# A change to a kernel

A Trainium2 kernel in Tile for eight cores. Each change is traced through the code before it is run; then its result is given, and at the end why.

## The inputs

From the reference program:

~~~python
D_MODEL = 1024
BATCH = 1
SEQ = 2048
DEPTH = 1
N_MIXERS = 4
EPS = 1e-6
D_FF = 4 * D_MODEL
A_CHUNK = 128
A_GROUPS = 8
A_WIDTH = D_MODEL
A_GDIM = A_WIDTH // A_GROUPS
B_WIDTH = D_MODEL
B_KSIZE = 3
C_WINDOWS = (2, 4, 8, 16)
C_GROUPS = len(C_WINDOWS)
C_GDIM = D_MODEL // C_GROUPS
D_HEADS = 16
D_LAT = 128
D_VDIM = D_MODEL // D_HEADS
D_IDX_HEADS = 8
D_IDX_DIM = 64
D_TOPK_MAX = 256
D_QBLOCK = 128
D_SPLITS = (D_HEADS * D_LAT,
            D_HEADS * D_LAT + D_LAT,
            D_HEADS * D_LAT + D_LAT + D_IDX_HEADS * D_IDX_DIM,
            D_HEADS * D_LAT + D_LAT + D_IDX_HEADS * D_IDX_DIM + D_IDX_DIM)
D_IN_COLS = D_SPLITS[-1] + D_IDX_HEADS
kernel_name = "hybrid_interleaved_sgu_conv_pool_dsa"
_drawn_inputs = setup_float32
def setup_float32(seed: int = 0) -> dict:
    key = jax.random.key(0)
    ks = iter(jax.random.split(key, 32))
    nA, nB, nC, nD = _type_counts()
    f32 = jnp.float32
    def nrm(shape, scale):
        return jax.random.normal(next(ks), shape, f32) * scale
    def gain(shape):
        return 1.0 + 0.02 * jax.random.normal(next(ks), shape, f32)
    return {
        "x": jax.random.normal(next(ks), (BATCH, SEQ, D_MODEL), f32),
        "norm_mix_g": gain((DEPTH, D_MODEL)),
        "norm_mlp_g": gain((DEPTH, D_MODEL)),
        "final_g": gain((D_MODEL,)),
        "a_w_in": nrm((nA, D_MODEL, 2 * A_WIDTH), D_MODEL ** -0.5),
        "a_v_g": gain((nA, A_WIDTH)),
        "a_w_s": nrm((nA, A_GROUPS, A_CHUNK, A_CHUNK), A_CHUNK ** -0.5),
        "a_b_s": gain((nA, A_GROUPS, A_CHUNK)),
        "a_w_out": nrm((nA, A_WIDTH, D_MODEL), A_WIDTH ** -0.5),
        "b_w_in": nrm((nB, D_MODEL, 3 * B_WIDTH), D_MODEL ** -0.5),
        "b_conv_w": nrm((nB, B_KSIZE, 1, B_WIDTH), B_KSIZE ** -0.5),
        "b_w_out": nrm((nB, B_WIDTH, D_MODEL), B_WIDTH ** -0.5),
        "c_w_in": nrm((nC, D_MODEL, D_MODEL), D_MODEL ** -0.5),
        "c_w_grp": nrm((nC, C_GROUPS, C_GDIM, C_GDIM), C_GDIM ** -0.5),
        "c_scale": gain((nC, D_MODEL)),
        "d_w_in": nrm((nD, D_MODEL, D_IN_COLS), D_MODEL ** -0.5),
        "d_kv_g": gain((nD, D_LAT)),
        "d_w_uv": nrm((nD, D_HEADS, D_LAT, D_VDIM), D_LAT ** -0.5),
        "d_w_out": nrm((nD, D_HEADS * D_VDIM, D_MODEL), (D_HEADS * D_VDIM) ** -0.5),
        "mlp_w1": nrm((DEPTH, D_MODEL, D_FF), D_MODEL ** -0.5),
        "mlp_w2": nrm((DEPTH, D_FF, D_MODEL), D_FF ** -0.5),
    }
def setup_float32(seed=0):
    import zlib
    import numpy as np
    out = dict(_drawn_inputs(seed))
    spreads = {}
    factors = {'norm_mix_g': 3.306,
     'norm_mlp_g': 12.53,
     'final_g': 9.009,
     'a_v_g': 26.976,
     'a_b_s': 18.958}
    for name, (base, spread) in spreads.items():
        noise = np.random.default_rng([zlib.crc32(name.encode()), seed]).standard_normal(out[name].shape)
        drawn = base * np.exp(spread * noise) if base else spread * noise
        out[name] = __import__('jax').numpy.asarray(drawn.astype(out[name].dtype))
    for name, factor in factors.items():
        out[name] = (out[name] * factor).astype(out[name].dtype)
    return out
def setup_inputs():
    return {k: jnp.asarray(v).astype(jnp.bfloat16) for k, v in setup_float32(0).items()}
~~~

## The kernel

This version passes the check below.

~~~python
from concourse import mybir, bass
from concourse.libnrt import PhysicalAddress, get_dma_mask_from_physical, logical_to_physical_core_id
from concourse.masks import make_identity
BF = mybir.dt.bfloat16
F32 = mybir.dt.float32
F32R = mybir.dt.float32r
ACT = mybir.ActivationFunctionType
ALU = mybir.AluOpType
EPS = 1e-6
ENG = mybir.EngineType
N_ARMS = 128
PIECES = [(0, 64, 2), (64, 32, 4), (96, 32, 4)]
def input_shard_spec():
    return {"x": (None, ("core_a", "core_b", "hbm"), None)}
def kernel(tc, ins, outs):
    nc = tc.nc
    x = ins["x"][0]
    w_in = ins["a_w_in"][0]
    w_s = ins["a_w_s"][0]
    w_out = ins["a_w_out"][0]
    w1 = ins["mlp_w1"][0]
    w2 = ins["mlp_w2"][0]
    out = outs[0][0]
    pid = nc.sync.partition_id()
    with (
        tc.sbuf_pool(name="w", bufs=22) as wp,
        tc.sbuf_pool(name="c", bufs=1) as cp,
        tc.sbuf_pool(name="a", bufs=1) as ap,
        tc.psum_pool(name="ps", bufs=1) as pp,
    ):
        def mm_ps():
            return pp.tile([128, 512], F32, name="mm", tag="bank", bufs=8)
        def tr_ps(n=4):
            return pp.tile([128, n, 128], BF, name="tr", tag="bank", bufs=8)
        small = cp.tile([8, 128], BF, name="small")
        small2 = cp.tile([128, 128], BF, name="small2")
        nc.gpsimd.dma_start(out=small[:], in_=ins["norm_mix_g"][0].rearrange("(k p) -> k p", p=128))
        w_in_r = w_in.rearrange("(k p) c -> p k c", p=128)
        vblk, ublk, oblk, w1blk, w2blk = [], [], [], [], []
        for b in range(4):
            vblk.append(wp.tile([128, 2, 1024], BF, name="wblk"))
        def load_v(e, k, c=slice(0, 1024)):
            e.dma_start(out=vblk[k // 2][:, k % 2, c], in_=w_in_r[:, k, 1024 + c.start:1024 + c.stop])
        H = [slice(0, 512), slice(512, 1024)]
        xTra = ap.tile([128, 8, 2, 128], BF, name="xTr")
        xTr = [xTra[:, :, t, :] for t in range(2)]
        fgp = {}
        ws = cp.tile([128, 8, 128], BF, name="ws", tag="ws")
        wsT = cp.tile([128, 8, 128], BF, name="wsT")
        bB = cp.tile([128, 8, 128], BF, name="bB")
        sq1 = ap.tile([128, 8, 2, 128], BF, name="sq1", tag="uT")
        def sq_x2(k):
            nc.scalar.activation(sq1[:, k:k + 2, :, :], xTra[:, k:k + 2, :, :], ACT.Square, scale=1.0 / 32.0)
        def load_xT(k):
            nc.sync.dma_start_transpose(out=xTra[:, k:k + 2, :, :].rearrange("c k t n -> c k (t n)"), in_=x[:, 128 * k:128 * k + 256])
        with tc.manual_schedule(engines={ENG.SP, ENG.Activation}):
            load_xT(0)
            load_v(nc.scalar, 0, H[0])
            load_v(nc.scalar, 0, H[1])
            load_v(nc.sync, 1)
            load_xT(2)
            nc.scalar.preload_act_table(ACT.Gelu_apprx_tanh)
            sq_x2(0)
            load_v(nc.scalar, 2)
            load_v(nc.sync, 3)
            load_xT(4)
            load_v(nc.sync, 4)
            load_v(nc.sync, 5)
            load_xT(6)
            for k in range(6, 8):
                load_v(nc.sync, k)
            for i in range(4):
                t_ = wp.tile([128, 8, 256], BF, name="wblk")
                for k in ((slice(0, 4), slice(4, 8)) if i == 0 else (slice(0, 8),)):
                    nc.sync.dma_start(out=t_[:, k, :], in_=w_in_r[:, k, i * 256:(i + 1) * 256])
                ublk.append(t_)
                if i == 2:
                    nc.sync.dma_start(out=bB[:], in_=ins["a_b_s"][0].partition_broadcast(128))
                if i == 1:
                    nc.sync.dma_start_transpose(out=ws[:].rearrange("s g t -> s (g t)").unsqueeze(1), in_=w_s.rearrange("g t s -> (g t) s"))
            w_out_r = w_out.rearrange("(k p) c -> p k c", p=128)
            for b in range(4):
                t_ = wp.tile([128, 2, 1024], BF, name="wblk")
                for i in range(2 if b == 3 else 1):
                    n = 1 if b == 3 else 2
                    nc.sync.dma_start(out=t_[:, i:i + n, :], in_=w_out_r[:, 2 * b + i:2 * b + i + n, :])
                oblk.append(t_)
            w1_r = w1.rearrange("(k p) c -> p k c", p=128)
            for b in range(16):
                t_ = wp.tile([128, 8, 256], BF, name="wblk")
                nc.sync.dma_start(out=t_[:], in_=w1_r[:, :, b * 256:(b + 1) * 256])
                w1blk.append(t_)
        fg = cp.tile([128, 1024], BF, name="fg")
        fgp[2] = cp.tile([128, 512], BF, name="fgp2", tag="ws")
        fgp[4] = cp.tile([128, 256], BF, name="fgp4")
        warm = cp.tile([128, 512], BF, name="warm")
        nc.vector.memset(warm[:], 0.0)
        nc.vector.memset(small2[:], 0.0)
        ident = cp.tile([128, 128], BF, name="ident")
        make_identity(nc, ident[:])
        triu = cp.tile([128, 128], BF, name="triu")
        nc.gpsimd.memset(triu[:], 1.0)
        nc.gpsimd.affine_select(out=triu[:], in_=triu[:], compare_op=ALU.is_ge, fill=0.0, base=0,
                                pattern=[[1, 128]], channel_multiplier=-1)
        with tc.manual_schedule(engines={ENG.Pool}):
            for j, g in ((8, "a_v_g"), (0, "norm_mlp_g")):
                nc.gpsimd.dma_start(out=small2[j:j + 8, :], in_=ins[g][0].rearrange("(k p) -> k p", p=128))
        mhalf = cp.tile([128, 2], F32, name="mhalf")
        nc.vector.memset(mhalf[:], -0.5)
        epst = cp.tile([128, 1], F32, name="epst")
        nc.vector.memset(epst[:], EPS)
        pair, pairb = {}, {}
        for h_ in (2, 4):
            n = 128 // h_
            m = cp.tile([128, 128], BF, name=f"pairb{h_}")
            nc.gpsimd.tensor_copy(m[:, 0:n], ident[:, 0:n])
            for h in range(1, h_):
                nc.gpsimd.tensor_tensor(m[:, 0:n], m[:, 0:n], ident[:, n * h:n * h + n], ALU.add)
            for h in range(1, h_):
                nc.gpsimd.tensor_copy(m[:, n * h:n * h + n], m[:, 0:n])
            pairb[h_] = m
            pair[h_] = cp.tile([128, 128], F32, name=f"pair{h_}")
            nc.gpsimd.tensor_copy(pair[h_][:], m[:])
        junk = cp.tile([128, 1024], BF, name="junk")
        junkv = cp.tile([128, 512], BF, name="junkv")
        def rstd_of(ms, name, ms2=None):
            r = ap.tile([128, 1], F32, name=name)
            bias = epst
            if ms2 is not None:
                bias = ap.tile([128, 1], F32, name=name + "e")
                nc.vector.tensor_scalar(bias[:], ms, EPS, None, ALU.add)
                ms = ms2
            nc.scalar.activation(r[:], ms, ACT.Sqrt, bias=bias[:])
            nc.vector.reciprocal(r[:], r[:])
            return r
        xTa = ap.tile([128, 8, 2, 128], BF, name="xTa")
        xT = [xTa[:, :, t, :] for t in range(2)]
        junk4 = ap.tile([128, 4, 512], BF, name="junk4", tag="x1T")
        un = ap.tile([128, 2, 2, 256], F32, name="un", tag="x1T")
        usT = [ap.tile([128, 8, 128], BF, name=f"usT{t}") for t in range(2)]
        uT = ap.tile([128, 8, 2, 128], BF, name="uT", tag="uT")
        sT = [ap.tile([128, 8, 128], BF, name=f"sT{t}", tag=f"p{t}") for t in range(2)]
        ones = cp.tile([128, 128], BF, name="ones")
        nc.vector.memset(ones[:], 1.0)
        ones32 = cp.tile([128, 128], F32, name="ones32")
        nc.vector.memset(ones32[:], 1.0)
        x1T = ap.tile([128, 8, 2, 128], BF, name="x1T", tag="x1T")
        smT = cp.tile([128, 3, 8], F32, name="smT")
        v = [ap.tile([128, 1024], BF, name=f"v{t}", tag=f"p{t}") for t in range(2)]
        vh = [ap.tile([128, 1024], BF, name=f"vh{t}", tag=f"q{t}") for t in range(2)]
        x1 = ap.tile([128, 1024], BF, name="x1r")
        x1p = [ap.tile([128, 1024 // H_], BF, name=f"x1p{p}") for p, (_, _, H_) in enumerate(PIECES)]
        x1Tb = [ap.tile([128, 8, 128], BF, name=f"x1Tb{t}", tag=f"q{t}") for t in range(2)]
        x1P = ap.tile([128, 8, 128], BF, name="x1P", tag="p1")
        PJ = [(0, 4), (4, 2), (6, 2)]
        rr2 = [None, None]
        order = tc.manual_schedule(engines={ENG.PE, ENG.DVE, ENG.Activation, ENG.Pool})
        with order:
            wps = mm_ps()
            def warm_pe(n, cols=512):
                for _ in range(n):
                    nc.tensor.matmul(wps[:, 0:cols], warm[:, 0:128], warm[:, 0:cols], start=True, stop=True)
            warm_pe(5)
            def small_T():
                ps = mm_ps()
                nc.tensor.matmul(ps[:, 0:16], small2[:], ident[:, 0:16], start=True, stop=True)
                nc.vector.tensor_copy(smT[:, 1:3, :].rearrange("p j k -> p (j k)"), ps[:, 0:16])
            def transposes(src):
                out_ = []
                for i in range(2):
                    ps = tr_ps()
                    for k in range(4):
                        nc.tensor.transpose(ps[:, k, :], src[:, (4 * i + k) * 128:(4 * i + k + 1) * 128], ident[:])
                    out_.append(ps)
                return out_
            sqa = ap.tile([128, 2, 2, 128], BF, name="sqa")
            sqb = ap.tile([128, 2, 2, 128], BF, name="sqb")
            def sq_add(o, a, b):
                nc.vector.tensor_tensor(o, a, b, ALU.add)
            def xg2(k, g=None):
                g = smT[:, 0, :] if g is None else g
                nc.vector.tensor_scalar(xTa[:, k, :, :], xTra[:, k, :, :], g[:, k:k + 1], None, ALU.mult)
            def ws_T():
                nc.vector.tensor_tensor(wsT[:], ws[:], triu[:].unsqueeze(1).to_broadcast([128, 8, 128]), ALU.mult)
            vps = [[mm_ps() for _ in range(2)] for _ in range(2)]
            def do_v(t, k, cs=(0, 1)):
                for c in cs:
                    nc.tensor.matmul(vps[t][c][:], xTa[:, k, t, :], vblk[k // 2][:, k % 2, H[c]], start=k == 0, stop=k == 7)
            gps = mm_ps()
            nc.tensor.matmul(gps[:, 0:8], small[:], ident[0:8, 0:8], start=True, stop=True)
            warm_pe(1, 256)
            xg2(0, gps)
            xg2(1, gps)
            nc.vector.tensor_copy(smT[:, 0, :], gps[:, 0:8])
            xg2(2)
            xg2(3)
            sq_x2(2)
            for k in range(2):
                do_v(0, k)
                do_v(1, k)
            sq_x2(4)
            xg2(4)
            xg2(5)
            sq_add(sqa[:], sq1[:, 0:2, :, :], sq1[:, 2:4, :, :])
            sq_add(sqa[:, 0], sqa[:, 0], sqa[:, 1])
            sq_add(sqb[:, 0], sq1[:, 4, :, :], sq1[:, 5, :, :])
            for k in range(2, 6):
                for t in range(2):
                    do_v(t, k)
            sq_x2(6)
            xg2(6)
            xg2(7)
            sq_add(sqa[:, 0], sqa[:, 0], sqb[:, 0])
            sq_add(sqb[:, 1], sq1[:, 6, :, :], sq1[:, 7, :, :])
            small_T()
            do_v(0, 6)
            ms1 = mm_ps()
            for t in range(2):
                for i, sq_ in enumerate((sqa[:, 0, t, :], sqb[:, 1, t, :])):
                    nc.tensor.matmul(ms1[:, t:t + 1], sq_, ones[:, 0:1], start=i == 0, stop=i == 1)
            rs1 = ap.tile([128, 2], F32, name="rs1")
            nc.vector.tensor_scalar(rs1[:], ms1[:, 0:2], EPS, None, ALU.add)
            nc.gpsimd.tensor_tensor(rs1[:], rs1[:], mhalf[:], ALU.pow)
            rstd1 = [rs1[:, 0:1], rs1[:, 1:2]]
            dg = ap.tile([128, 2, 128], F32, name="dg")
            for t in range(2):
                nc.vector.tensor_scalar(dg[:, t, :], ident[:], rstd1[t], None, ALU.mult)
            do_v(1, 6)
            do_v(0, 7)
            do_v(1, 7)
            rB = ap.tile([128, 256], F32, name="rB")
            def do_rB():
                rBp = mm_ps()
                nc.tensor.matmul(rBp[:, 0:256], ones32[:].bitcast(F32R), dg[:].rearrange("p t n -> p (t n)").bitcast(F32R), start=True, stop=True)
                nc.vector.tensor_copy(rB[:], rBp[:, 0:256])
            msv = ap.tile([128, 2, 2], F32, name="msv")
            for t in range(2):
                for c in range(2):
                    nc.scalar.activation(v[t][:, H[c]], vps[t][c][:], ACT.Gelu_apprx_tanh, scale=rstd1[t])
                    if t and c:
                        nc.scalar.activation(junk4[:, 3, :], v[t][:, H[c]], ACT.Square, scale=1.0 / 32.0, accum_out=msv[:, c, t:t + 1])
                    else:
                        nc.vector.scalar_tensor_tensor(junk4[:, 2 * t + c, :], v[t][:, H[c]], 1.0 / 1024.0, v[t][:, H[c]], ALU.mult,
                                                       ALU.mult, accum_out=msv[:, c, t:t + 1])
            sv = ap.tile([128, 2], F32, name="sv")
            nc.vector.scalar_tensor_tensor(sv[:], msv[:, 0, :], EPS, msv[:, 1, :], ALU.add, ALU.add)
            nc.gpsimd.tensor_tensor(sv[:], sv[:], mhalf[:], ALU.pow)
            ws_T()
            def do_vh(t):
                nc.vector.tensor_scalar(vh[t][:], v[t][:], sv[:, t:t + 1], None, ALU.mult)
            def do_u(j, halves=(0, 1)):
                ps = ups[j] if j in ups else mm_ps()
                for i in halves:
                    for k in range(8):
                        nc.tensor.matmul(ps[:, i * 256:(i + 1) * 256], ublk[j][:, k, i * 128:(i + 1) * 128],
                                         xTa[:, k, :, :].rearrange("p a b -> p (a b)"), start=k == 0, stop=k == 7)
                ups[j] = ps
            ups = {}
            def u_ev(j):
                ps = ups[j]
                nc.vector.tensor_tensor(un[:, j % 2, :, :], ps[:].rearrange("p (i n) -> p i n", i=2),
                                        rB[:].unsqueeze(1).to_broadcast([128, 2, 256]), ALU.mult)
                nc.scalar.activation(uT[:, 2 * j:2 * j + 2, :, :].rearrange("p g t n -> p (g t n)"),
                                     un[:, j % 2, :, :].rearrange("p i n -> p (i n)"), ACT.Gelu_apprx_tanh)
            def s_mm(t):
                out_ = []
                for i in range(2):
                    ps = mm_ps()
                    for j in range(4):
                        g = 4 * i + j
                        nc.tensor.matmul(ps[:, j * 128:(j + 1) * 128], vh[t][:, g * 128:(g + 1) * 128], wsT[:, g, :],
                                         start=True, stop=True)
                    out_.append(ps)
                return out_
            def s_ev(t, ps, g0, g1):
                for g in range(g0, g1):
                    nc.vector.scalar_tensor_tensor(sT[t][:, g, :], ps[g // 4][:, (g % 4) * 128:(g % 4 + 1) * 128],
                                                   smT[:, 2, g:g + 1], bB[:, g, :], ALU.mult, ALU.add)
            def do_us(t, g0, g1):
                nc.vector.tensor_tensor(usT[t][:, g0:g1, :], sT[t][:, g0:g1, :], uT[:, g0:g1, t, :], ALU.mult)
            ms2 = ap.tile([128, 1], F32, name="ms2")
            def do_wout(t):
                ps = [mm_ps(), mm_ps()]
                for k in range(8):
                    for j in range(8):
                        nc.tensor.matmul(ps[j // 4][:, (j % 4) * 128:(j % 4 + 1) * 128], oblk[k // 2][:, k % 2, j * 128:(j + 1) * 128],
                                         usT[t][:, k, :], start=k == 0 and j % 4 == 0, stop=k == 7 and j % 4 == 3)
                for i in range(2):
                    ks = slice(4 * i, 4 * i + 4)
                    nc.vector.tensor_tensor(x1Tb[t][:, ks, :], ps[i][:].rearrange("c (k n) -> c k n", k=4), xTr[t][:, ks, :], ALU.add)
                    for k in range(4 * i, 4 * i + 4):
                        if i == 0:
                            nc.scalar.activation(x1T[:, k, t, :], x1Tb[t][:, k, :], ACT.Copy, scale=smT[:, 1, k:k + 1])
                        else:
                            nc.vector.tensor_scalar(x1T[:, k, t, :], x1Tb[t][:, k, :], smT[:, 1, k:k + 1], None, ALU.mult)
            def do_x1P():
                for p, (r0, n, H_) in enumerate(PIECES):
                    j0, J = PJ[p]
                    nc.vector.tensor_copy(x1P[:, j0:j0 + J, :].rearrange("c j (h n) -> c h j n", h=H_),
                                          x1Tb[1][:, :, r0:r0 + n].rearrange("c (h j) n -> c h j n", h=H_))
            def do_ms2():
                nc.scalar.activation(junk[:], x1[:], ACT.Square, scale=1.0 / 32.0, accum_out=ms2[:])
                for p, (r0, n, H_) in enumerate(PIECES):
                    w = 1024 // H_
                    nc.scalar.activation(junk[:, 0:w], x1p[p][:], ACT.Square, scale=1.0 / 32.0, accum_out=ms2p[:, p:p + 1])
            ms2p = ap.tile([128, 3], F32, name="ms2p")
            rr2p = ap.tile([128, 3], F32, name="rr2p")
            def pair_sum(ps, ms, H):
                nc.tensor.matmul(ps, pair[H][:].bitcast(F32R), ms.bitcast(F32R), start=True, stop=True)
            hl2 = ap.tile([128, 2, 3], BF, name="hl2")
            def do_rr2_p(stage):
                if stage == 0:
                    nc.vector.tensor_copy(hl2[:, 0, :], ms2p[:])
                    nc.vector.tensor_tensor(hl2[:, 1, :], ms2p[:], hl2[:, 0, :], ALU.subtract)
                    return
                ps = mm_ps()
                for H, c in ((2, slice(0, 1)), (4, slice(1, 3))):
                    for i in range(2):
                        nc.tensor.matmul(ps[:, c], pairb[H][:], hl2[:, i, c], start=i == 0, stop=i == 1)
                nc.vector.tensor_scalar(inv_rr2[:], ps[:, 0:3], EPS, None, ALU.add)
                nc.vector.reciprocal(rr2p[:], inv_rr2[:])
                nc.vector.tensor_scalar(rr2s[:], rr2p[:, 2:3], 1.0 / 32.0, None, ALU.mult)
            inv_rr2 = ap.tile([128, 3], F32, name="inv_rr2")
            rr2s = ap.tile([128, 1], F32, name="rr2s")
            def do_rr2():
                r = ap.tile([128, 1], F32, name="rr20")
                nc.vector.tensor_scalar(r[:], ms2[:], EPS, None, ALU.add)
                nc.vector.reciprocal(r[:], r[:])
                rr2[0] = r
            do_u(0, (0,))
            do_rB()
            do_u(0, (1,))
            do_u(1)
            do_u(2, (0,))
            u_ev(0)
            do_vh(0)
            do_vh(1)
            u_ev(1)
            sps0 = s_mm(0)
            do_u(2, (1,))
            sps1 = s_mm(1)
            s_ev(0, sps0, 0, 4)
            do_us(0, 0, 4)
            u_ev(2)
            do_u(3)
            s_ev(0, sps0, 4, 8)
            do_us(0, 4, 6)
            s_ev(1, sps1, 0, 2)
            u_ev(3)
            s_ev(1, sps1, 2, 4)
            do_us(0, 6, 8)
            do_us(1, 0, 4)
            s_ev(1, sps1, 4, 8)
            do_us(1, 4, 8)
            do_wout(0)
            do_wout(1)
            do_x1P()
            with tc.manual_schedule(engines={ENG.SP}):
                nc.sync.dma_start_transpose(out=x1[:].rearrange("n (k c) -> n k c", c=128), in_=x1Tb[0][:].rearrange("c k n -> c (k n)"))
                for p in range(3):
                    j0, J = PJ[p]
                    nc.sync.dma_start_transpose(out=x1p[p][:].rearrange("q (j c) -> q j c", c=128),
                                                in_=x1P[:, j0:j0 + J, :].rearrange("c j q -> c (j q)"))
                w2_r = w2.rearrange("(k p) c -> p k c", p=128)
                for b in range(16):
                    t_ = wp.tile([128, 2, 1024], BF, name="wblk")
                    for k in (range(2) if b >= 12 else (slice(0, 2),)):
                        ks = k if isinstance(k, slice) else slice(k, k + 1)
                        nc.sync.dma_start(out=t_[:, ks, :], in_=w2_r[:, 2 * b + ks.start:2 * b + ks.stop, :])
                    w2blk.append(t_)
                nc.sync.dma_start(out=fg[:], in_=ins["final_g"][:].partition_broadcast(128))
                for H_, t_ in fgp.items():
                    nc.sync.dma_start(out=t_[:], in_=ins["final_g"][:].rearrange("(h w) -> h w", h=H_).unsqueeze(1).to_broadcast([H_, 128 // H_, 1024 // H_]))
            aT = ap.tile([128, 32, 2, 128], BF, name="aT")
            aps = {}
            def up(b, t):
                if b not in aps:
                    aps[b] = mm_ps()
                for j in range(2):
                    for k in range(8):
                        w = w1blk[b][:, k, j * 128:(j + 1) * 128]
                        if t is None:
                            nc.tensor.matmul(aps[b][:, j * 256:(j + 1) * 256], w,
                                             x1T[:, k, :, :].rearrange("p a b -> p (a b)"), start=k == 0, stop=k == 7)
                        else:
                            o = j * 256 + t * 128
                            nc.tensor.matmul(aps[b][:, o:o + 128], w, x1T[:, k, t, :], start=k == 0, stop=k == 7)
            def sq(b):
                rl = ap.tile([128, 512], BF, name="rl", bufs=3)
                nc.scalar.activation(rl[:], aps[b][:], ACT.Relu)
                nc.vector.tensor_tensor(aT[:, 2 * b:2 * b + 2, :, :].rearrange("p j t n -> p (j t n)"), rl[:], rl[:], ALU.mult)
            up(0, 0)
            up(1, 0)
            up(2, 0)
            up(3, 0)
            for b in range(4):
                up(b, 1)
                sq(b)
            for b in range(4, 16):
                up(b, None)
                sq(b)
                if b == 12:
                    do_ms2()
                    do_rr2()
                    do_rr2_p(0)
                elif b == 14:
                    do_rr2_p(1)
            nc.scalar.preload_act_table(ACT.Sqrt)
            ev = ap.tile([128, 8, 1024], BF, name="every")
            LANDS = [[(1, 8)], [(1, 8)], [(1, 3), (3, 6), (6, 7), (7, 8)]]
            evs = ap.tile([128, 7, 1024], BF, name="everys")
            evp = [[evs[t0:t0 + n, r0 - 1:r1 - 1, :] for r0, r1 in LANDS[p]] for p, (t0, n, _) in enumerate(PIECES)]
            mine = [ap.tile([128, 1024 // H], BF, name=f"mine{p}") for p, (_, _, H) in enumerate(PIECES)]
            xgl = ap.tile([128, 256], BF, name="xgl")
            x2 = ap.tile([128, 1024], F32, name="x2", tag="x1T")
            xg = ap.tile([128, 1024], F32, name="xg", tag="uT")
            ms3 = ap.tile([128, 2], F32, name="ms3")
            ms3p = ap.tile([128, 3, 2], F32, name="ms3p")
            r3p = ap.tile([128, 3], F32, name="r3p")
            def send(cc, parts, groups, local):
                for arm in tc.SwitchCoreId([ENG.Pool], n=N_ARMS):
                    node, rank = arm.node_id_4, arm.logical % 8
                    if rank == 0:
                        cc.wait_entry_barrier(synchronizes=[g[3] for g in groups])
                        for r0, r1, sem, land in groups:
                            total = 0
                            for r in range(r0, r1):
                                src = logical_to_physical_core_id(arm.logical + r, node)
                                total += get_dma_mask_from_physical(src, arm.pa.phys).bit_count()
                            cc.wait_inc(sem, total, acquire=[land])
                    else:
                        dst = logical_to_physical_core_id(arm.logical - rank, node)
                        pa = PhysicalAddress.from_phys(dst, node_id=node)
                        sem = next(g[2] for g in groups if g[0] <= rank < g[1])
                        pieces = [([src_ap], [bass.Dst(dst_of(rank), rid=pa.rid, pnc=pa.pnc, write_sem=sem.sem)])
                                  for dst_of, src_ap in parts]
                        mask = get_dma_mask_from_physical(arm.pa.phys, dst)
                        cc.remote_dma_fused([bass.RemoteDMATransfer(dma_engine_mask=mask, pieces=pieces)], local_sem=local)
                        cc.wait_inc(local, mask.bit_count(), acquire_for_writing=[src_ap for _, src_ap in parts])
            out_t = out.rearrange("(r t p) f -> t p r f", t=2, p=128)
            out_r = out.rearrange("(r t) f -> t r f", r=8)
            def down_p(p, c, nch, k0, k1, ps):
                r0, n, H = PIECES[p]
                w = 1024 // H
                cw = w // nch
                for k in range(k0, k1):
                    for q in range(0, 128, 32):
                        h, r = q // n, r0 + q % n
                        nc.tensor.matmul(ps[q:q + 32, 0:cw], aT[:, k, 1, r:r + 32],
                                         w2blk[k // 2][:, k % 2, h * w + c * cw:h * w + c * cw + cw],
                                         start=k == 0 and p < 2, stop=k == 31, tile_position=(0, q))
            hl = [ap.tile([128, 2], BF, name=f"hl{p}") for p in range(2)]
            def split(p):
                ms = ms3p[:, p, 0:1]
                nc.vector.tensor_copy(hl[p][:, 0:1], ms)
                nc.vector.tensor_tensor(hl[p][:, 1:2], ms, hl[p][:, 0:1], ALU.subtract)
            def tile_sum(ps, p, H):
                for q in range(0, 128, 32):
                    for i in range(2):
                        nc.tensor.matmul(ps[q:q + 32, :], pairb[H][:, q:q + 32], hl[p][:, i:i + 1], start=i == 0, stop=i == 1,
                                         tile_position=(0, q))
            xs = ap.tile([128, 256], BF, name="xs", tag="p0")
            def make_xs():
                nc.vector.tensor_scalar(xs[:], x1p[2][:], inv_rr2[:, 2:3], None, ALU.mult)
            def evac_last(ps):
                nc.scalar.activation(junk[:, 0:256], ps[:, 0:256], ACT.Square, scale=rr2s[:], accum_out=ms3p[:, 2, 0:1])
                nc.vector.scalar_tensor_tensor(xgl[:], ps[:, 0:256], rr2p[:, 2:3], fgp[4][:], ALU.mult, ALU.mult)
            def evac_p(p, c, nch, ps):
                cw = 1024 // PIECES[p][2] // nch
                cs = slice(c * cw, c * cw + cw)
                o = 512 * (p % 2)
                x2p, xgp = x2[:, o:o + 512], xg[:, o:o + 512]
                nc.vector.scalar_tensor_tensor(x2p[:, cs], ps[:, 0:cw], rr2p[:, p:p + 1], x1p[p][:, cs], ALU.mult, ALU.add)
                nc.scalar.activation(junk[:, cs], x2p[:, cs], ACT.Square, scale=1.0 / 32.0, accum_out=ms3p[:, p, c:c + 1])
                nc.vector.tensor_tensor(xgp[:, cs], x2p[:, cs], fgp[PIECES[p][2]][:, cs], ALU.mult)
            def norm_p(p, nch):
                r0, n, H = PIECES[p]
                w = 1024 // H
                ps = mm_ps()
                if p < 2:
                    tile_sum(ps[:, 0:1], p, H)
                if p == 2:
                    pair_sum(ps[:, 0:1], ms3p[:, p, 0:1], H)
                    r = r3p[:, p:p + 1]
                    nc.scalar.activation(r, ps[:, 0:1], ACT.Sqrt, bias=epst[:])
                    nc.vector.reciprocal(r, r)
                    nc.vector.tensor_scalar(mine[p][:], xgl[:], r, None, ALU.mult)
                    return
                r = r3p[:, p:p + 1]
                nc.scalar.activation(r, ps[:, 0:1], ACT.Sqrt, bias=epst[:])
                nc.vector.reciprocal(r, r)
                xgp = xg[:, 512 * (p % 2):512 * (p % 2) + w]
                m = mine[p][:]
                nc.scalar.activation(m[:, 0:w // 2], xgp[:, 0:w // 2], ACT.Copy, scale=r)
                nc.vector.tensor_scalar(m[:, w // 2:w], xgp[:, w // 2:w], r, None, ALU.mult)
            def store_mine(p, e, c):
                r0, n, H = PIECES[p]
                e.dma_start(out=out_r[128 + r0:128 + r0 + n, 0, :].rearrange("n (h w) -> h n w", h=H), in_=mine[p][:], cond=c)
            def store_p(p):
                r0, n, _ = PIECES[p]
                for i, ((a, b), t) in enumerate(zip(LANDS[p], evp[p])):
                    e, c = (nc.scalar, pid_act == 0) if i == 2 else (nc.sync, pid == 0)
                    if i == 2:
                        store_mine(p, e, c)
                    e.dma_start(out=out_r[128 + r0:128 + r0 + n, a:b, :], in_=t, cond=c)
            pid_act = nc.scalar.partition_id()
            with tc.collective(replica_groups=[list(range(8))], shared_outs=[ev[:, 1:8, :]] + [evs[:]], sems=7) as cc:
                yps = [mm_ps(), mm_ps()]
                for k in range(32):
                    for c in range(2):
                        nc.tensor.matmul(yps[c][:], aT[:, k, 0, :], w2blk[k // 2][:, k % 2, H[c]], start=k == 0, stop=k == 31)
                for c in range(2):
                    ps = yps[c]
                    nc.vector.scalar_tensor_tensor(x2[:, H[c]], ps[:], rr2[0][:], x1[:, H[c]], ALU.mult, ALU.add)
                    nc.scalar.activation(junk[:, H[c]], x2[:, H[c]], ACT.Square, scale=1.0 / 32.0, accum_out=ms3[:, c:c + 1])
                    nc.vector.tensor_tensor(xg[:, H[c]], x2[:, H[c]], fg[:, H[c]], ALU.mult)
                r3 = rstd_of(ms3[:, 0:1], "rstd3", ms3[:, 1:2])
                nc.scalar.activation(ev[:, 0, H[0]], xg[:, H[0]], ACT.Copy, scale=r3[:])
                nc.vector.tensor_scalar(ev[:, 0, H[1]], xg[:, H[1]], r3[:], None, ALU.mult)
                nc.sync.dma_start(out=out_t[0][:, 0, :], in_=ev[:, 0, :], cond=pid == 0)
                send(cc, [(lambda r: ev[:, r, :], ev[:, 0, :])], [(1, 8, cc.sems[0], ev[:, 1:8, :])], cc.sems[0])
                nc.sync.dma_start(out=out_t[0][:, 1:8, :], in_=ev[:, 1:8, :], cond=pid == 0)
                def finish_p(p, nch):
                    norm_p(p, nch)
                    r0, n, H = PIECES[p]
                    w = 1024 // H
                    def dst_of(h):
                        return lambda r: evs[r0:r0 + n, r - 1, w * h:w * h + w]
                    groups = [(a, b, cc.sems[1 + p + i], evp[p][i]) for i, (a, b) in enumerate(LANDS[p])]
                    if p < 2:
                        store_mine(p, nc.sync, pid == 0)
                    send(cc, [(dst_of(h), mine[p][n * h:n * h + n, :]) for h in range(H)], groups, cc.sems[0])
                    store_p(p)
                NCH = [2, 1, 1]
                make_xs()
                for p in range(3):
                    for c in range(NCH[p]):
                        ps = mm_ps()
                        if p == 2:
                            for q in range(0, 128, 32):
                                nc.tensor.matmul(ps[q:q + 32, 0:256], ident[:, q:q + 32], xs[:], start=True, stop=False, tile_position=(0, q))
                        down_p(p, c, NCH[p], 0, 14, ps)
                        if p and c == 0:
                            finish_p(p - 1, NCH[p - 1])
                        down_p(p, c, NCH[p], 14, 32, ps)
                        if p == 2:
                            evac_last(ps)
                        else:
                            evac_p(p, c, NCH[p], ps)
                    if p < 2:
                        if NCH[p] == 2:
                            nc.vector.tensor_tensor(ms3p[:, p, 0:1], ms3p[:, p, 0:1], ms3p[:, p, 1:2], ALU.add)
                        split(p)
                finish_p(2, NCH[2])
~~~

## The check

Each version is built for the chip and then run in the instruction-level simulator with its race detector on. The run must end, and the outputs must be finite and agree with the reference within bounds. A version can fail by a data race, a semaphore race, a deadlock, NaN or inf, wrong values, a read of memory that it has not written, or a refusal by the build. The simulator fills memory that was never written with NaN and refuses most reads of bytes that still belong to an earlier tile. Tile gives a tile its slot at its first write; tiles of one tag take their slots in the order in which the code first writes them, while other ready work may be reordered; a deadlock over slots is found when the kernel is built. The race detector takes semaphore waits and drains, with what follows from them, as order. Queue order serves between TensorE's matmuls and transposes, except in the row-tile case below; on another engine it does not order a compute instruction's write after an earlier compute instruction's read, whatever the distance. It also counts as data races, when nothing orders them, two engines on one PSUM bank and 32-partition quadrant, reads included; two matmuls from different row tiles of one tiling mode into one bank and quadrant; and two Pool instructions in which different Q7 cores both read or both write the same 16 partitions, the cores being counted from each operand's start partition. A wait on an engine's compute instruction covers its earlier compute instructions. Most reads of SBUF or PSUM bytes last written under another tensor's name are refused, padding included.

## Change 1, to the kernel above

~~~diff
--- before.py
+++ after.py
@@ -107,6 +107,8 @@
                 nc.gpsimd.dma_start(out=small2[j:j + 8, :], in_=ins[g][0].rearrange("(k p) -> k p", p=128))
         mhalf = cp.tile([128, 2], F32, name="mhalf")
         nc.vector.memset(mhalf[:], -0.5)
+        ms3l = cp.tile([128, 2], F32, name="ms3l")
+        nc.vector.memset(ms3l[:], 0.0)
         epst = cp.tile([128, 1], F32, name="epst")
         nc.vector.memset(epst[:], EPS)
         pair, pairb = {}, {}
@@ -120,7 +122,7 @@
                 nc.gpsimd.tensor_copy(m[:, n * h:n * h + n], m[:, 0:n])
             pairb[h_] = m
             pair[h_] = cp.tile([128, 128], F32, name=f"pair{h_}")
-            nc.gpsimd.tensor_copy(pair[h_][:], m[:])
+            nc.gpsimd.tensor_copy(pair[h_][:].bitcast(F32R), m[:])
         junk = cp.tile([128, 1024], BF, name="junk")
         junkv = cp.tile([128, 512], BF, name="junkv")
         def rstd_of(ms, name, ms2=None):
@@ -224,7 +226,7 @@
             rstd1 = [rs1[:, 0:1], rs1[:, 1:2]]
             dg = ap.tile([128, 2, 128], F32, name="dg")
             for t in range(2):
-                nc.vector.tensor_scalar(dg[:, t, :], ident[:], rstd1[t], None, ALU.mult)
+                nc.vector.tensor_scalar(dg[:, t, :].bitcast(F32R), ident[:], rstd1[t], None, ALU.mult)
             do_v(1, 6)
             do_v(0, 7)
             do_v(1, 7)
@@ -463,7 +465,7 @@
             def make_xs():
                 nc.vector.tensor_scalar(xs[:], x1p[2][:], inv_rr2[:, 2:3], None, ALU.mult)
             def evac_last(ps):
-                nc.scalar.activation(junk[:, 0:256], ps[:, 0:256], ACT.Square, scale=rr2s[:], accum_out=ms3p[:, 2, 0:1])
+                nc.scalar.activation(junk[:, 0:256], ps[:, 0:256], ACT.Square, scale=rr2s[:], accum_out=ms3l[:, 0:1].bitcast(F32R))
                 nc.vector.scalar_tensor_tensor(xgl[:], ps[:, 0:256], rr2p[:, 2:3], fgp[4][:], ALU.mult, ALU.mult)
             def evac_p(p, c, nch, ps):
                 cw = 1024 // PIECES[p][2] // nch
@@ -480,7 +482,7 @@
                 if p < 2:
                     tile_sum(ps[:, 0:1], p, H)
                 if p == 2:
-                    pair_sum(ps[:, 0:1], ms3p[:, p, 0:1], H)
+                    pair_sum(ps[:, 0:2], ms3l[:], H)
                     r = r3p[:, p:p + 1]
                     nc.scalar.activation(r, ps[:, 0:1], ACT.Sqrt, bias=epst[:])
                     nc.vector.reciprocal(r, r)
~~~

### Trace

1. The hunks in order.
   - Hunk 1: new tile `ms3l`, [128, 2] F32 in pool `c` (bufs=1, own tag), with `nc.vector.memset(ms3l[:], 0.0)`.
   - Hunk 2: the GpSimd copy into `pair[h_]` writes through `.bitcast(F32R)`.
   - Hunk 3: the VectorE write of `dg[:, t, :]` goes through `.bitcast(F32R)`.
   - Hunk 4: `evac_last` puts its accumulator in `ms3l[:, 0:1].bitcast(F32R)` instead of `ms3p[:, 2, 0:1]`.
   - Hunk 5: `pair_sum(ps[:, 0:2], ms3l[:], H)` replaces a one-column moving operand by two columns.

2. Hunk 1, space and order. `ms3l` holds 8 bytes per partition, so growth is negligible even with padding. The memset stands before `order = tc.manual_schedule(...)`, beside the memsets of `mhalf` and `epst`. It writes both columns under the name `ms3l`. Column 1 is never written again, so it stays 0.0. Column 0 is written a second time by ScalarE; VectorE to ScalarE is a tracked write-after-write on one tile, and Tile emits the semaphore. Closed by the memset covering `ms3l[:]` whole.

3. Hunk 2. `nc.gpsimd.tensor_copy(pair[h_][:].bitcast(F32R), m[:])` reads bf16 and writes a 4-byte type in SBUF. Both operands start at partition 0, so the Q7 cores keep their own 16 partitions. The values are 0 and 1: `m` sums `ident` slices, n=64 for h_=2 and n=32 for h_=4, each row having a single one per n columns. Any F32R rounding leaves 0 and 1 exact. `pair[2]` is written but unread, since `pair_sum` is called only with H=4.

4. Hunk 3. `dg[:, t, :]` is ident times `rstd1[t]`. Is the rounding harmful? `do_rB` already multiplies `dg[:]...bitcast(F32R)` by `ones32[:].bitcast(F32R)`, so the PE reads the same format either way. If the write rounds to fewer mantissa bits, rB changes by a small relative amount and then multiplies u, which is stored as bf16. The scalar operand `rstd1[t]` stays F32, a [128,1] pointer. Does a producer rule remain unmet for `ones32`, whose memset is still plain F32? That line and its matmul are unchanged in the passing version, so the diff adds no new demand on it.

5. Hunk 4. ScalarE reads PSUM `ps[:, 0:256]`, writes `junk` in bf16, and the accumulator goes to `ms3l[:, 0:1]` as F32R, 4 bytes at a 4-byte boundary. Does the accumulator add to the memset or to old content? The accumulator output sums the results along the free dimension and writes them; were it to add, the start is 0.0 and the answer is the same. Is an F32R accumulator legal? The Trainium skill's DMA page says a float32r source is read as float32; for an accumulator output the skill does not say. "Low-precision accumulation" is a named builder check, but F32R is four bytes wide, and nothing printed ranks it with bf16. This stays a residual risk.

6. Does anyone still read `ms3p[:, 2, 0:1]`? Readers of `ms3p`: `split(p)` for p<2, the add of columns for p=0 (NCH 2), and `pair_sum`, now moved. `evac_p` is for p<2 only. No orphan read remains.

7. Hunk 5. Inside `pair_sum`: `pair[4][:].bitcast(F32R)` is 128x128, `ms.bitcast(F32R)` is [128, 2], output `ps[:, 0:2]` of `mm_ps()`, 8 bytes in one bank, start and stop set. Shapes match: K=128, M=128, N=2. `ms3l` column 0 is produced by ScalarE after `down_p(2, 0, 1, 14, 32, ps)`, and `finish_p(2, 1)` follows. Column 1 is 0.0, so `ps[:, 1]` is 0 and unread. The Sqrt reads `ps[:, 0:1]`, as before.

8. Value check for column 0. With scale `rr2s` = rr2/32, `Square` sums to the mean-square part of a quarter row; `pair[4]`'s 32-periodic ones add the four quarters. Reduced F32R precision is a relative error far under bf16 steps of `mine[2]`.

9. PSUM and slots. `norm_p` takes one `mm_ps()` as before; the bank count is unchanged. The only ScalarE reader `Sqrt` waits on the matmul. VectorE and ScalarE both read the p=2 accumulation bank in `evac_last`; that pairing is unchanged, and Tile serializes two engines in one bank.

10. Weighing. No race, slot or value fault follows from the steps. The edits are consistent: the two F32R matmuls' data-carrying operands now have F32R producers, and the moving operand has an even count. The riskiest new access is the F32R accumulator into `ms3l[:, 0:1]`, read with column 1 by the two-column matmul; the memset of `ms3l[:]` closes the unwritten-column worry. The remaining doubt is a build refusal over the F32R output types. The forecast is a pass.

Verdict before the run: it passes the check (chance of passing: 77 in 100).

### Result

The version was refused by the build.

~~~text
ValueError: Not accumulating in float32! This might be a precision bug. Fix or silence `with nc.allow_low_precision(reason=...):`
~~~

## Trying a fix

The builder refuses an accumulation here whose output type is not float32. The message names no line; the likely one is in `evac_last`, where hunk 4 gives the ScalarE `Square` the output `accum_out=ms3l[:, 0:1].bitcast(F32R)`. It sums 256 squares per partition, and step 5 left its type as an open risk: four bytes wide, F32R is still a type other than float32. Every other `accum_out` is an F32 or BF-independent view of an F32 tile, and hunks 2 and 3 only copy or multiply. Unless the check is silenced, a repair has to keep the sum in F32 and still give `pair_sum` an F32R-produced column. Dropping the bitcast alone would lose the latter, so the sum returns to `ms3p[:, 2, 0:1]` and a VectorE copy converts it into `ms3l`.

~~~diff
--- before.py
+++ after.py
@@ -466,6 +466,7 @@
                 nc.vector.tensor_scalar(xs[:], x1p[2][:], inv_rr2[:, 2:3], None, ALU.mult)
             def evac_last(ps):
-                nc.scalar.activation(junk[:, 0:256], ps[:, 0:256], ACT.Square, scale=rr2s[:], accum_out=ms3l[:, 0:1].bitcast(F32R))
+                nc.scalar.activation(junk[:, 0:256], ps[:, 0:256], ACT.Square, scale=rr2s[:], accum_out=ms3p[:, 2, 0:1])
                 nc.vector.scalar_tensor_tensor(xgl[:], ps[:, 0:256], rr2p[:, 2:3], fgp[4][:], ALU.mult, ALU.mult)
+                nc.vector.tensor_copy(ms3l[:, 0:1].bitcast(F32R), ms3p[:, 2, 0:1])
             def evac_p(p, c, nch, ps):
                 cw = 1024 // PIECES[p][2] // nch
~~~

The accumulator output is a plain F32 view again, as in the passing version, and the copy accumulates nothing. Tile orders `Square`, the copy and the two-column matmul by their tiles; column 1 keeps the zero of the memset. No slot or byte is added. A later refusal hidden by this one, over an F32R output or the two-column matmul, is the remaining risk; the values tolerate the rounding. A pass is likely. Chance of passing: 88 in 100.

The patched version passed the check.

The run confirms that the build accepts an F32 accumulator followed by an F32R copy, and that no second fault lay behind the refusal; the patched version was not run on a chip. For the check, the patch cures the fault. It gives up the direct F32R write, at the price of one more VectorE instruction. The try's "an F32 or BF-independent view" should read: a plain F32 view. Its "has to" holds for the aim of the change only, and outside `nc.allow_low_precision`: the kernel before the change passed with a plain F32 column in `pair_sum`, and in the patched version the memsets of `ones32` and of column 1 of `ms3l` still write plain F32 before F32R matmuls.

## Why change 1 failed

The rule comes from the build's message: an `activation` that accumulates must do so into an output typed float32, unless it stands under `nc.allow_low_precision`, which silences the check. The refusal of a four-byte F32R output shows that the build compares the dtype, and `mybir.dt.float32r` is a separate dtype from `mybir.dt.float32`. Before the change the accumulator was an F32 tile with no bitcast, and that protected the line. A copy or a multiply may produce F32R, since neither accumulates.

On a chip. The build refuses this version, so no program exists and nothing reaches a chip.

The trace in hindsight. Step 5 went wrong. It reached the right operand, then wrote "F32R is four bytes wide, and nothing printed ranks it with bf16". That assumed, unchecked, that the check goes by width, although the kernel defines `F32R = mybir.dt.float32r` separately from `F32`. The DMA line cited there, a float32r source being read as float32, concerns DMA casts; the same sentence on the Trainium skill's DMA page says that a float32r destination always casts, which counts the two as different dtypes.

Step 10 named a build refusal over F32R output types as the remaining doubt, yet forecast a pass. That doubt also covered hunks 2 and 3, whose F32R outputs stand unchanged in the patched version, which the build accepts.

Steps 3, 6 and 7 hold in their counts and readers for the version as changed. In the patched version `ms3p[:, 2, 0:1]` again has a reader, the VectorE copy.

To carry over. When a change bitcasts the `accum_out` operand of an `activation`, compare its dtype with float32 by name, not by width: outside `nc.allow_low_precision` the builder refuses an F32R accumulator there. Where the consumer wants an F32R-typed value, accumulate in F32 and convert the finished sum with a copy.
